# A change to a kernel

A Trainium2 kernel in raw Bass for eight cores. Each change is traced through the code before it is run; then its result is given, and at the end why.

## The inputs

From the reference program:

~~~python
D_MODEL = 1024
BATCH = 16
SEQ = 2048
DEPTH = 1
HEAD_DIM = 64
ROPE_DIM = HEAD_DIM // 4
ROPE_THETA = 500000.0
Q_BLOCK = 128
NSA_HEADS = 8
NSA_GROUPS = 2
NSA_HPG = NSA_HEADS // NSA_GROUPS
CMP_LEN = 32
CMP_STRIDE = 16
CMP_HIDDEN = 256
SLC_LEN = 64
SLC_TOPK = 8
WINDOW = 512
FORCE_BONUS = 1.0e4
DIFF_HEADS = 4
DIFF_V_DIM = 2 * HEAD_DIM
FFN_HIDDEN = ((8 * D_MODEL // 3 + 255) // 256) * 256
DEEPNORM_ALPHA = (2 * DEPTH) ** 0.25
DEEPNORM_BETA = (8 * DEPTH) ** -0.25
NEG = -1.0e30
LN_EPS = 1e-5
RMS_EPS = 1e-5
NSA_Q = NSA_HEADS * HEAD_DIM
NSA_KV = NSA_GROUPS * HEAD_DIM
DIFF_QK = DIFF_HEADS * 2 * HEAD_DIM
DIFF_V = DIFF_HEADS * DIFF_V_DIM
IN_WIDTHS = (NSA_Q, NSA_KV, NSA_KV, NSA_KV, NSA_KV, NSA_KV, NSA_KV, 3 * NSA_HEADS,
             DIFF_QK, DIFF_QK, DIFF_V, 2 * D_MODEL)
IN_IS_VALUE = (False, False, True, False, True, False, True, False, False, False, True, False)
def setup_inputs(seed: int = 0) -> dict:
    key = jax.random.key(seed)
    ks = jax.random.split(key, 20)
    D = D_MODEL
    beta = DEEPNORM_BETA
    def nrm(k, shape, scale):
        return jax.random.normal(k, shape, jnp.float32) * scale
    x = nrm(ks[0], (BATCH, SEQ, D), 1.0)
    in_keys = jax.random.split(ks[1], len(IN_WIDTHS))
    w_in = jnp.concatenate(
        [nrm(kk, (DEPTH, D, w), D ** -0.5 * (beta if is_v else 1.0))
         for kk, w, is_v in zip(in_keys, IN_WIDTHS, IN_IS_VALUE)], axis=-1)
    cmp_pe = nrm(ks[2], (DEPTH, 2, CMP_LEN, HEAD_DIM), 0.1)
    cmp_w1 = nrm(ks[3], (DEPTH, 2, CMP_LEN * HEAD_DIM, CMP_HIDDEN), (CMP_LEN * HEAD_DIM) ** -0.5)
    cmp_b1 = nrm(ks[4], (DEPTH, 2, CMP_HIDDEN), 0.01)
    cmp_w2 = nrm(ks[5], (DEPTH, 2, CMP_HIDDEN, HEAD_DIM), CMP_HIDDEN ** -0.5)
    diff_lambda = nrm(ks[6], (DEPTH, 4, HEAD_DIM), 0.1)
    diff_norm_g = 1.0 + nrm(ks[7], (DEPTH, DIFF_V_DIM), 0.01)
    w_branch_a = nrm(ks[8], (DEPTH, NSA_Q, D), NSA_Q ** -0.5 * beta)
    w_branch_b = nrm(ks[9], (DEPTH, DIFF_V, D), DIFF_V ** -0.5 * beta)
    w_o = nrm(ks[10], (DEPTH, D, D), D ** -0.5 * beta)
    ln1_g = 1.0 + nrm(ks[11], (DEPTH, D), 0.01)
    ln1_b = nrm(ks[12], (DEPTH, D), 0.01)
    w_gate_up = nrm(ks[13], (DEPTH, D, 2 * FFN_HIDDEN), D ** -0.5 * beta)
    w_down = nrm(ks[14], (DEPTH, FFN_HIDDEN, D), FFN_HIDDEN ** -0.5 * beta)
    ln2_g = 1.0 + nrm(ks[15], (DEPTH, D), 0.01)
    ln2_b = nrm(ks[16], (DEPTH, D), 0.01)
    return {"x": x, "w_in": w_in, "cmp_pe": cmp_pe, "cmp_w1": cmp_w1, "cmp_b1": cmp_b1,
            "cmp_w2": cmp_w2, "diff_lambda": diff_lambda, "diff_norm_g": diff_norm_g,
            "w_branch_a": w_branch_a, "w_branch_b": w_branch_b, "w_o": w_o,
            "ln1_g": ln1_g, "ln1_b": ln1_b, "w_gate_up": w_gate_up, "w_down": w_down,
            "ln2_g": ln2_g, "ln2_b": ln2_b}
~~~

## The kernel

This version passes the check below. Parts that the changes do not touch are left out, as marked.

~~~python
import itertools
import math
from contextlib import ExitStack
import numpy as np
import concourse.bass as bass
import concourse.mybir as mybir
from concourse.bass_utils import run_bass_kernel_spmd
F32 = mybir.dt.float32
BF16 = mybir.dt.bfloat16
AF = mybir.ActivationFunctionType
ALU = mybir.AluOpType
AX = mybir.AxisListType
SEQ = 2048
DM = 1024
NTT = 16
NQ = 4
# ... lines 17 to 19 left out
ALPHA = 2.0 ** 0.25
# ... lines 21 to 37 left out
def prep_shared(inp):
# ... lines 39 to 63 left out
    w1 = np.asarray(inp["cmp_w1"], np.float32)[0]
# ... lines 65 to 74 left out
    after = np.concatenate([pet[:, :, 1:], pet[:, :, :1]], axis=2)
# ... lines 76 to 85 left out
def make_consts():
# ... lines 87 to 92 left out
    half = 8
# ... lines 94 to 111 left out
    cs = np.arange(127)[:, None] * 16
# ... lines 113 to 120 left out
        tt = n * 128 + np.arange(128)
# ... lines 122 to 131 left out
IN_SHAPES = {
    "x": [NSEQ * SEQ, DM],
    "wn": [128, 8, 10 * 128], "wnv": [128, 8, 280],
    "wd": [128, 8, 10 * 128], "wdv": [128, 8, 512], "wgm": [128, 8, 2048],
    "wa": [128, 4, 1024], "wb": [128, 4, 1024], "wo": [128, 8, 1024],
    "wgu": [128, 8, NHC * 256], "wdn": [128, NHC, 1024],
    "w1": [4, 128, 16, 128], "w2k": [128, 2, 128], "w2v": [128, 2, 64], "b1": [128, 4], "pet": [128, 64],
    "dl": [128, 256], "ng": [128, 1],
    "ln1_g": [128, DM], "ln1_b": [128, DM], "ln2_g": [128, DM], "ln2_b": [128, DM],
# ... lines 141 to 145 left out
BASE = 16512
SHARED = {
    "npp": "proj projV cmp1 cmp2", "nap": "nqk npv selT yT",
    "dpp": "dproj dprojV", "dap": "dqk dpv dyT", "mgp": "gm0 gm1 bra brb", "wop": "wo hpose",
    "ffp": "ffg ffu dn", "npa": "un_a gt xh sgm",
# ... lines 151 to 157 stand in the diff
SEM_OF = {signal: sem for sem, signals in SHARED.items() for signal in signals.split()}
class Marks:
    def __init__(self, nc, es, known):
        self.nc, self.es, self.known = nc, es, known
        self.sems, self.count, self.values = {}, {}, {}
    def sem(self, signal):
        name = SEM_OF.get(signal, signal)
# ... lines 165 to 168 left out
    def tick(self, name, point, by=1):
        sem, of = self.sem(name), SEM_OF.get(name, name)
        self.count[of] += by
        self.values[name, point] = self.count[of]
        return sem, by
    def land(self, name, point):
        return self.tick(name, point, 16)
    def at(self, name, point):
        return self.sem(name), self.known.get((name, point), 1)
# ... lines 178 to 185 left out
UNITS = [(kind, j, tg) for kind, j in [("r", 0), ("r", 1), ("c", 0), ("c", 1)] + [("q", j) for j in range(4)]
         + [("k", 0), ("k", 1)] for tg in range(4)]
# ... lines 188 to 193 left out
def nsa_steps(s):
    units = [(s, g, Q) for g in range(2) for Q in range(NQ)]
    out = []
    def head_banks(u, hh):
        Q = u[2]
# ... lines 199 to 207 left out
    def add(segs, **more):
# ... lines 209 to 214 left out
    for i, u in enumerate(units):
        base = []
        for hh in range(4):
# ... lines 218 to 220 left out
            for j in range(0, len(banks), 2):
                segs = []
                for jj, bank in enumerate(banks[j:j + 2]):
                    off = 512 * jj
# ... lines 225 to 230 left out
        for j, (hh, last, segs) in enumerate(base):
            add(segs, unit=u, unit_starts=j == 0 and u[2] > 0)
# ... lines 233 to 236 left out
            out[n0 + 12]["selT"] = units[i + 1]
        ends = [n for n in range(n0, len(out)) for x in out[n]["segs"] if x[0] == "sel" and x[10]]
        out[ends[1] + 3]["yT"].append((u, 0))
        if i:
            out[n0 + 2]["yT"].append((units[i - 1], 1))
# ... lines 242 to 247 stand in the diff
    ends = []
    for H in range(4):
        for Q in range(NQ):
            d = [(4 * Q + o, 128 * o) for o in range(4)]
            every = [[(kb, 0, 0, False)] for kb in range(4 * Q)]
            every += [[(*d[0], 0, True)], [(*d[1], 0, True), (*d[3], 384, True)], [(*d[2], 0, True)]]
            for i, segs in enumerate(every):
                out.append({"segs": segs, "H": H, "Q": Q, "f": H * NQ + Q, "first": i == 0, "last": i == len(every) - 1,
                            "masked": segs[0][3], "width": max(off + 512 - c0 for kb, c0, off, m in segs),
                            "rms": None, "level": None, "turn": None})
            ends.append(len(out) - 1)
    for f, m in enumerate(ends[:-1]):
        out[m + 8]["rms"] = f
        out[m + 6]["level"] = f
        out[m + 8]["turn"] = f
    return out
def emit(nc, es, known):
    M = Marks(nc, es, known)
    tick, land, at = M.tick, M.land, M.at
    D = {n: nc.dram_tensor(n, shp, F32, kind="ExternalInput").ap() for n, shp in IN_SHAPES.items()}
    out_d = nc.dram_tensor("out", [NSEQ * SEQ, DM], F32, kind="ExternalOutput").ap()
    pe, act, dve, pool, sp = nc.tensor, nc.scalar, nc.vector, nc.gpsimd, nc.sync
    where = {}
    def region(name, lo, hi):
        where[name] = [BASE + int(lo * KB), BASE + int(hi * KB)]
    def place(reg, name, shape, dt):
        n = 4 if dt == F32 else 2
        for d_ in shape[1:]:
            n *= d_
        off = (where[reg][0] + 63) // 64 * 64
        assert off + n <= where[reg][1], (name, off + n - where[reg][1])
        where[reg][0] = off + n
        return nc.alloc_sbuf_tensor_at(name, shape, dt, offset=off, align_bytes=64).ap()
    ps = es.enter_context(nc.psum_tensor("ps", [128, 8, 512], F32))
    def pb(i):
        return ps[:, i, :]
# ... lines 284 to 362 left out
    region("dwv", 191, 199)
    wdv = place("dwv", "wdv", [128, 8, 512], BF16)
    region("dp", 117, 140)
# ... lines 366 to 368 left out
    region("da", 117, 147)
# ... lines 370 to 378 left out
    region("MT", 68, 100)
    MT = place("MT", "MT", [128, 8, SEQ], BF16)
    region("mg", 100, 117)
    sg0 = [place("mg", f"sg0{i}", [128, 512], BF16) for i in range(2)]
    sg1 = [place("mg", f"sg1{i}", [128, 512], BF16) for i in range(2)]
    t0_ = [place("mg", f"mt0{i}", [128, 512], F32) for i in range(2)]
    t1_ = [place("mg", f"mt1{i}", [128, 512], F32) for i in range(2)]
    region("mgw", 147, 164)
    region("mgv", 187, 195)
    WA = place("mgw", "WA", [128, 4, 1024], BF16)
    WB = place("mgw", "WB", [128, 4, 1024], BF16)
    mwbuf = [place("mgv", f"mwbuf{i}", [128, 8, 128], BF16) for i in range(4)]
    region("z2", 100, 164)
# ... lines 392 to 398 stand in the diff
    st6 = [place("wo1", f"st6{i}", [128, 2, 6], F32) for i in range(2)]
    mv = [place("wo1", f"mv{i}", [128, 2], F32) for i in range(4)]
# ... lines 401 to 421 stand in the diff
        return out_d[s * SEQ + tt * 128:s * SEQ + (tt + 1) * 128, :]
    def end_stage(eng, name, s, k):
        eng.drain().then_inc(*tick("end_" + name, (s, k)))
        for other in ("pe", "act", "dve", "pool", "sp"):
            if other != name:
                eng.wait_ge(*at("end_" + other, (s, k)))
    def proj(bank, w, tg, width=128):
        for k in range(8):
            mm = pe.matmul(pb(bank)[0:width, :], lhsT=w[:, k, :], rhs=xT[:, k, tg * 512:(tg + 1) * 512],
                           start=k == 0, stop=k == 7)
        return mm
    def x_load(s, tt):
        if tt >= 3:
            sp.wait_ge(*at("xb", (s, tt - 3)))
        sp.dma_start(out=xf[tt % 3][:], in_=x_rows(s, tt)).then_inc(*land(f"xf{tt % 3}", (s, tt)))
# ... lines 437 to 442 left out
    def x_cast(s, tt):
# ... lines 444 to 446 left out
        act.copy(out=xb[tt % 2][:], in_=xf[tt % 3][:]).then_inc(*tick("xb", (s, tt)))
    def x_keep(eng, s, tt, bank):
        eng.wait_ge(*at("xpose", (s, tt)))
        to, got = xT[:, :, tt * 128:(tt + 1) * 128], pbf(bank).rearrange("p (k t) -> p k t", k=8)
        if eng is act:
            act.copy(out=to, in_=got).then_inc(*tick("xT_a", (s, tt)))
# ... lines 453 to 455 left out
        for tt in range(NTT):
# ... lines 457 to 461 left out
        for tt in range(NTT):
# ... lines 463 to 465 left out
        for tt in range(NTT):
# ... lines 467 to 473 left out
        for tt in range(NTT):
            x_load(s, tt)
        end_stage(sp, "sp", s, "x")
    def np_weights(s, u):
        if u >= 4:
            pool.wait_ge(*at("proj", (s, 4 * (u - 4) + 3)))
        pool.dma_start(out=wbuf[u % 4][:], in_=D["wn"][:, :, u * 128:(u + 1) * 128],
                       max_dma_last_dim=2048).then_inc(*land(f"wbuf{u % 4}", (s, u)))
    def rotate(s, stage, n, p_, cs, a_, b_, to, done):
        key = (s, stage, n)
# ... lines 484 to 486 left out
        dve.tensor_tensor(out=b_[64:128, :], in0=p_[0:64, :], in1=ropes[0:64, cs], op=ALU.mult).then_inc(*tick(sig, key))
        dve.wait_ge(*at(sig, key))
        dve.tensor_tensor(out=to[:, cs], in0=a_[:], in1=b_[:], op=ALU.add).then_inc(*tick(done, (s, n)))
    def pe_np(s):
        for n in range(40):
            kind, j, tg = UNITS[n]
# ... lines 493 to 497 left out
            proj(n % 8, wbuf[n // 4 % 4], tg).then_inc(*tick("proj", (s, n)))
# ... lines 499 to 502 left out
        for it in range(4):
# ... lines 504 to 512 left out
        for tt in range(NTT):
# ... lines 514 to 538 left out
    def np_copies(eng, copy, who, s, n):
        kind, j, tg = UNITS[n]
# ... lines 541 to 543 left out
        if kind == "c":
            first = 1 if tg == 0 else 0
            copy(out=KC2[j][0:64, g, t0:t0 + 512], in_=p_[rows, :])
            copy(out=KC2[j][64:128, g, t0 + first - 1:t0 + 511], in_=p_[rows, first:512]).then_inc(*tick(who, (s, n)))
        else:
            copy(out=(KE, KW)[j][g][0:64, t0:t0 + 512], in_=p_[rows, :]).then_inc(*tick(who, (s, n)))
    def act_np(s):
        for n in range(40):
            kind, j, tg = UNITS[n]
            if kind == "q":
                act.wait_ge(*at("proj", (s, n)))
                act.copy(out=QU[j][:, tg * 512:(tg + 1) * 512], in_=pb(n % 8)).then_inc(*tick("un_a", (s, n)))
# ... lines 556 to 558 left out
        for tt in range(NTT):
# ... lines 560 to 573 left out
    def dve_np(s):
# ... lines 575 to 586 left out
        for n in range(40):
            kind, j, tg = UNITS[n]
            cs = slice(tg * 512, (tg + 1) * 512)
# ... lines 590 to 593 left out
            elif kind == "q":
                dve.wait_ge(*at("un_a", (s, n)))
                dve.tensor_copy(out=Tq[2 * j][0:64, cs], in_=p_[0:64, :])
                dve.tensor_copy(out=Tq[2 * j + 1][0:64, cs], in_=p_[64:128, :]).then_inc(*tick("un_v", (s, n)))
# ... lines 598 to 601 left out
        def gate(it):
            dve.wait_ge(*at("sgm", (s, it)))
            dve.tensor_tensor(out=gT[:, it].rearrange("p g j -> p (g j)"), in0=xh[it][:], in1=sgm[it % 2][:],
                              op=ALU.mult).then_inc(*tick("gT", (s, it)))
        for it in range(4):
            dve.wait_ge(*at("cmp1", (s, it)))
            dve.tensor_tensor(out=hb[it][:], in0=pb(4 + it)[:, 128:129], in1=b1[:, it:it + 1], op=ALU.add).then_inc(
                *tick("hb", (s, it)))
        for it in range(4):
# ... lines 611 to 614 left out
            dve.tensor_tensor(out=x2[i][:], in0=xh[it][:], in1=xh[it][:], op=ALU.mult).then_inc(*tick("x2", (s, it, 0)))
            dve.wait_ge(*at("x2", (s, it, 0)))
            dve.tensor_scalar(out=x2[i][:], in0=x2[i][:], scalar1=0.044715, scalar2=1.0, op0=ALU.mult,
                              op1=ALU.add).then_inc(*tick("x2", (s, it, 1)))
            dve.wait_ge(*at("x2", (s, it, 1)))
            dve.tensor_tensor(out=x2[i][:], in0=x2[i][:], in1=xh[it][:], op=ALU.mult).then_inc(*tick("x2", (s, it, 2)))
# ... lines 621 to 631 left out
    def pool_np(s):
# ... lines 633 to 636 left out
        for kv in range(2):
            for g in range(2):
                pool.dma_start(out=KC2[kv][:, g, SEQ:SEQ + 32], in_=D["pet"][:, 32 * kv:32 * kv + 32],
                               max_dma_last_dim=2048).then_inc(*land(f"pet{kv}", (s, g) if g == 0 else s))
        for it in range(2):
            pool.dma_start(out=w1h[it][:], in_=D["w1"][it], max_dma_last_dim=2048).then_inc(*land(f"w1h{it}", s))
        for u in range(4, 8):
            np_weights(s, u)
        for it in range(2, 4):
            pool.dma_start(out=w1h[it][:], in_=D["w1"][it], max_dma_last_dim=2048).then_inc(*land(f"w1h{it}", s))
        pool.wait_ge(*at("vones", (s, 0)))
        for g in range(2):
            pool.dma_start(out=VC[g][:, 64:97], in_=D["ovaug"], max_dma_last_dim=2048).then_inc(*land(f"ov{g}", s))
        for g in range(2):
            pool.dma_start(out=KE[g][64:96, :], in_=D["efull"], max_dma_last_dim=2048).then_inc(*land(f"ke{g}", s))
        pool.dma_start(out=wnv[:], in_=D["wnv"], max_dma_last_dim=2048).then_inc(*land("wnv", s))
        for u in range(8, 10):
            np_weights(s, u)
        pool.dma_start(out=w2k[:], in_=D["w2k"], max_dma_last_dim=2048).then_inc(*land("w2k", s))
        pool.dma_start(out=w2v[:], in_=D["w2v"], max_dma_last_dim=2048).then_inc(*land("w2v", s))
# ... lines 657 to 659 left out
    def sp_np(s):
        sp.dma_start(out=ropec[:], in_=D["ropec"]).then_inc(*land("ropec", s))
        sp.dma_start(out=ropes[:], in_=D["ropes"]).then_inc(*land("ropes", s))
        sp.dma_start(out=b1[:], in_=D["b1"]).then_inc(*land("b1", s))
        sp.dma_start(out=selvalid[:].rearrange("p n j -> p (n j)"), in_=D["selvalid"]).then_inc(*land("selvalid", s))
        sp.dma_start(out=seladdc[:].rearrange("p n j -> p (n j)"), in_=D["seladdc"]).then_inc(*land("seladdc", s))
# ... lines 666 to 672 left out
        for j in range(2):
            sp.wait_ge(*at("un_v", (s, 32 + 4 * j + 3)))
            sp.wait_ge(*at("un_a", (s, 32 + 4 * j + 3)))
            for g in range(2):
                to = (KE, KW)[j][g]
                for r in range(2):
                    i = 64 * r + 8 * (2 * j + g)
                    sp.dma_start(out=to[8 * r:8 * r + 8, :], in_=Rr[1][i:i + 8, :]).then_inc(*land("roped", (s, "k", j, g, r)))
# ... lines 681 to 785 left out
    def dve_na(s):
# ... lines 787 to 789 left out
        turn = itertools.count()
# ... lines 791 to 833 left out
        def masks(u):
            s_, g, Q = u
            cs = slice(Q * 512, (Q + 1) * 512)
# ... lines 837 to 884 left out
    def dp_weights(s, u):
        if u >= 4:
            pool.wait_ge(*at("dproj", (s, 4 * (u - 4) + 3)))
        pool.dma_start(out=dwbuf[u % 4][:], in_=D["wd"][:, :, u * 128:(u + 1) * 128],
                       max_dma_last_dim=2048).then_inc(*land(f"dwbuf{u % 4}", (s, u)))
# ... lines 890 to 899 left out
        for tt in range(NTT):
# ... lines 901 to 909 left out
    def dp_copy(eng, copy, s, n):
        j, tg = n // 4 - 2, n % 4
        eng.wait_ge(*at("dproj", (s, n)))
        copy(out=(QD if j < 4 else KD)[:, j % 4, tg * 512:(tg + 1) * 512], in_=pb(n % 8)).then_inc(*tick(dp_taker(n), (s, n)))
    def act_dp(s):
        for n in range(8, 40, 2):
            dp_copy(act, act.copy, s, n)
        for tt in range(1, NTT, 2):
            act.wait_ge(*at("dprojV", (s, tt)))
            act.copy(out=VD[:, tt, :, 0:128], in_=pb(tt % 8).rearrange("p (h e) -> p h e", h=4)).then_inc(
# ... lines 920 to 929 left out
        for tt in range(0, NTT, 2):
# ... lines 931 to 939 left out
        for i, to in enumerate((QD, KD)):
# ... lines 941 to 951 left out
    def pe_da(s):
        steps = diff_steps(s)
        def scores(n):
# ... lines 955 to 958 left out
            H, Q = st["H"], st["Q"]
# ... lines 960 to 981 left out
        def turn(f):
            pe.wait_ge(*at("dy", (s, f)))
            if f:
                pe.wait_ge(*at("yb", (s, f - 1)))
            for qb in range(4):
                mm = pe.transpose(out=pbf(7)[:, qb * 128:(qb + 1) * 128], in_=ydb[f % 2][:, qb, :], identity=ident[:])
            mm.then_inc(*tick("dyT", (s, f)))
# ... lines 989 to 1008 left out
    def pool_da(s):
# ... lines 1010 to 1012 left out
        for hf in range(2):
            pool.dma_start(out=WO[:, :, hf * 512:(hf + 1) * 512], in_=D["wo"][:, :, hf * 512:(hf + 1) * 512],
                           max_dma_last_dim=2048).then_inc(*land(f"wo{hf}", s))
        def root(f):
# ... lines 1017 to 1019 left out
            pool.tensor_scalar(out=rst4[f % 3][:], in0=ss4[f % 2][:], scalar1=128.0 * RMS_EPS, scalar2=None,
                               op0=ALU.add).then_inc(*tick("dsa", (s, f)))
# ... lines 1022 to 1037 left out
    def dve_da(s):
        steps = diff_steps(s)
        def close(f, n):
# ... lines 1041 to 1049 left out
            dve.tensor_scalar(out=l4[f % 2][:], in0=r8[f % 2][:, 4:8], scalar1=neglam[:, 0:1], scalar2=None,
                              op0=ALU.mult).then_inc(*tick("dsm", (s, f, 1)))
# ... lines 1052 to 1062 left out
            dve.tensor_tensor(out=sqd[:], in0=od[i_][:], in1=od[i_][:], op=ALU.mult).then_inc(*tick("dsm", (s, f, 3)))
# ... lines 1064 to 1066 left out
            dve.tensor_reduce(out=ss4[f % 2][:], in_=sqd[:], axis=AX.X, op=ALU.add).then_inc(*tick("dss", (s, f)))
            dve.wait_ge(*at("dss", (s, f)))
        def level(f):
# ... lines 1070 to 1072 left out
            dve.tensor_tensor(out=ydb[f % 2][:], in0=od[f % 3][:], in1=rst4[f % 3][:].unsqueeze(2).broadcast_to([128, 4, 128]),
                              op=ALU.mult).then_inc(*tick("dy", (s, f)))
            dve.wait_ge(*at("dy", (s, f)))
        def keep(f):
            H, Q = f // NQ, f % NQ
            dve.wait_ge(*at("dyT", (s, f)))
            dve.tensor_scalar(out=YB[:, H, Q * 512:(Q + 1) * 512], in0=pbf(7)[:, 0:512], scalar1=gcol[:, 0:1], scalar2=None,
                              op0=ALU.mult).then_inc(*tick("yb", (s, f)))
# ... lines 1081 to 1090 left out
    def sp_da(s):
        sp.dma_start(out=lng[:], in_=D["ln1_g"]).then_inc(*land("lng", s))
        end_stage(sp, "sp", s, "da")
    def mg_weights(s, m):
        for half in range(2):
# ... lines 1096 to 1099 left out
            pool.dma_start(out=mwbuf[u % 4][:], in_=D["wgm"][:, :, c0:c0 + 128], max_dma_last_dim=2048).then_inc(
                *land(f"mwbuf{u % 4}", (s, u)))
        pool.dma_start(out=WA[:, :, m * 128:(m + 1) * 128], in_=D["wa"][:, :, m * 128:(m + 1) * 128],
                       max_dma_last_dim=2048).then_inc(*land(f"mwbuf{2 * m % 4}", (s, "wab", m)))
        pool.dma_start(out=WB[:, :, m * 128:(m + 1) * 128], in_=D["wb"][:, :, m * 128:(m + 1) * 128],
                       max_dma_last_dim=2048).then_inc(*land(f"mwbuf{(2 * m + 1) % 4}", (s, "wab", m)))
    def pe_mg(s):
        for m in range(8):
            for half in range(2):
                pe.wait_ge(*at(f"mwbuf{(2 * m + half) % 4}", (s, "wab", m)))
            for tg in range(NQ):
                n = 4 * m + tg
                cs = slice(tg * 512, (tg + 1) * 512)
# ... lines 1113 to 1115 left out
                proj(b, mwbuf[2 * m % 4], tg).then_inc(*tick("gm0", (s, n)))
                if n >= 2:
                    pe.wait_ge(*at("sg1", (s, n - 2)))
                proj(b + 1, mwbuf[(2 * m + 1) % 4], tg).then_inc(*tick("gm1", (s, n)))
                if n >= 2:
                    pe.wait_ge(*at("mt0", (s, n - 2)))
                for kc in range(4):
                    mm = pe.matmul(pb(b + 2), lhsT=WA[:, kc, m * 128:(m + 1) * 128], rhs=YA[:, kc, cs], start=kc == 0,
                                   stop=kc == 3)
                mm.then_inc(*tick("bra", (s, n)))
                if n >= 2:
                    pe.wait_ge(*at("mt1", (s, n - 2)))
                for kc in range(4):
# ... lines 1129 to 1135 stand in the diff
            act.wait_ge(*at("gm0", (s, n)))
            if n >= 2:
                act.wait_ge(*at("mt1", (s, n - 2)))
# ... lines 1139 to 1145 stand in the diff
            cs = slice(tg * 512, (tg + 1) * 512)
            dve.wait_ge(*at("sg0", (s, n)))
            dve.wait_ge(*at("bra", (s, n)))
            if n >= 2:
                dve.wait_ge(*at("mtd", (s, n - 2)))
            dve.tensor_tensor(out=t0_[i][:], in0=pb(b + 2), in1=sg0[i][:], op=ALU.mult).then_inc(*tick("mt0", (s, n)))
            dve.wait_ge(*at("sg1", (s, n)))
            dve.wait_ge(*at("brb", (s, n)))
# ... lines 1154 to 1168 stand in the diff
        dve.wait_ge(*at("lnstat", (*key, 0)))
        dve.bn_aggr(out=mv_[:], in_=st6_[:]).then_inc(*tick("lnstat", (*key, 1)))
    def ln_factors(mv_, rstd_, key):
        pool.wait_ge(*at("lnstat", (*key, 1)))
        pool.tensor_scalar(out=rstd_[:, 0:1], in0=mv_[:, 1:2], scalar1=LN_EPS, scalar2=None, op0=ALU.add).then_inc(
            *tick("lnr", (*key, "e")))
        pool.wait_ge(*at("lnr", (*key, "e")))
        pool.tensor_tensor(out=rstd_[:, 0:1], in0=rstd_[:, 0:1], in1=mhalf[:, 0:1], op=ALU.pow).then_inc(
            *tick("lnr", (*key, 0)))
        pool.wait_ge(*at("lnr", (*key, 0)))
        pool.tensor_scalar(out=rstd_[:, 1:2], in0=mv_[:, 0:1], scalar1=-1.0, scalar2=rstd_[:, 0:1], op0=ALU.mult,
                           op1=ALU.mult).then_inc(*tick("lnr", (*key, 1)))
    def ln_level(z, rstd_, key):
        act.wait_ge(*at("lnr", (*key, 1)))
        act.activation(out=z, in_=z, func=AF.Identity, bias=rstd_[:, 1:2], scale=rstd_[:, 0:1]).then_inc(*tick("lnx", key))
    def ln_gain(z, g_, key):
        pool.wait_ge(*at("lnx", key))
        pool.tensor_tensor(out=z, in0=z, in1=g_[:], op=ALU.mult).then_inc(*tick("lng_p", key))
    def ln_shift(z, b_, to, key):
        dve.wait_ge(*at("lng_p", key))
        dve.tensor_tensor(out=to, in0=z, in1=b_[:], op=ALU.add).then_inc(*tick("lnh", key))
# ... lines 1190 to 1195 stand in the diff
            for k in range(8):
# ... lines 1197 to 1207 stand in the diff
                    for kc in range(8):
                        mm = pe.matmul(pb(b + hf), lhsT=MT[:, kc, tt * 128:(tt + 1) * 128],
                                       rhs=WO[:, kc, hf * 512:(hf + 1) * 512], start=kc == 0, stop=kc == 7)
# ... lines 1211 to 1217 stand in the diff
            if 2 <= tt < NTT + 2:
                t_ = tt - 2
# ... lines 1220 to 1273 stand in the diff
                pe.wait_ge(*at("xT_a", (s + 1, t_ - 2)))
            else:
# ... lines 1276 to 1301 stand in the diff
                b = 2 * (tt % ring)
# ... lines 1303 to 1309 stand in the diff
                    for jj in range(11):
                        mm = pe.matmul(pb(b + hf), lhsT=AT[:, jj, tt * 128:(tt + 1) * 128],
                                       rhs=WDN[:, jj, hf * 512:(hf + 1) * 512], start=jj == 0, stop=jj == 10)
                mm.then_inc(*tick("dn", (s, half, tt)))
                if half and s + 1 < NSEQ and tt >= 1:
                    next_x(tt - 1)
# ... lines 1316 to 1328 stand in the diff
                    act.wait_ge(*at("ffu", (s, 1, 43)))
                if tt < NTT:
                    x_cast(s + 1, tt)
# ... lines 1332 to 1353 stand in the diff
                                             op1=ALU.add).then_inc(*tick("z2", (s, half, tt)))
                else:
# ... lines 1356 to 1368 stand in the diff
            for jj in range(11):
                if half or jj >= 3:
                    ff_weights(s, 11 * half + jj)
# ... lines 1372 to 1377 stand in the diff
        if s + 1 < NSEQ:
            pool.wait_ge(*at("ffu", (s, 1, 43)))
            for u in range(4):
                np_weights(s + 1, u)
        pool.wait_ge(*at("flng", s))
        for tt in range(NTT + 1):
# ... lines 1384 to 1392 stand in the diff
            if s + 1 < NSEQ:
                if tt == 0:
                    for t_ in range(3):
                        x_load(s + 1, t_)
                if tt + 3 < NTT:
                    x_load(s + 1, tt + 3)
# ... lines 1399 to 1405 stand in the diff
    def pe_program():
        pe.wait_ge(*at("ident", 0))
        pe.wait_ge(*at("ones", 0))
        pe.wait_ge(*at("tri", 0))
# ... lines 1410 to 1432 left out
    def dve_program():
# ... lines 1434 to 1439 left out
        dve.tensor_tensor(out=dltmp[:, 64:128], in0=dl[:, 128:192], in1=dl[:, 192:256], op=ALU.mult).then_inc(
# ... lines 1441 to 1448 left out
        dve.tensor_scalar(out=gcol[:], in0=ng[:], scalar1=(1.0 - LAMBDA_INIT) * math.sqrt(128.0), scalar2=None, op0=ALU.mult).then_inc(
# ... lines 1450 to 1460 left out
    def pool_program():
        pool.dma_start(out=ident[:], in_=D["ident"], max_dma_last_dim=2048).then_inc(*land("ident", 0))
        pool.dma_start(out=ones[:], in_=D["ones"], max_dma_last_dim=2048).then_inc(*land("ones", 0))
        pool.dma_start(out=tri[:], in_=D["tri"], max_dma_last_dim=2048).then_inc(*land("tri", 0))
# ... lines 1465 to 1474 left out
    def sp_program():
        sp.dma_start(out=dl[:], in_=D["dl"]).then_inc(*land("dl", 0))
        sp.dma_start(out=ng[:], in_=D["ng"]).then_inc(*land("ng", 0))
# ... lines 1478 to 1509 left out
~~~

## The check

Each version is built for the chip and then run in the instruction-level simulator with its race detector on. The run must end, and the outputs must be finite and agree with the reference within bounds. A version can fail by a data race, a semaphore race, a deadlock, NaN or inf, wrong values, a read of memory that it has not written, or a refusal by the build. The simulator fills memory that was never written with NaN and refuses most reads of bytes that still belong to an earlier tile. The race detector takes semaphore waits and drains, with what follows from them, as order. Queue order serves between TensorE's matmuls and transposes, except in the row-tile case below; on another engine it does not order a compute instruction's write after an earlier compute instruction's read, whatever the distance. It also counts as data races, when nothing orders them, two engines on one PSUM bank and 32-partition quadrant, reads included; two matmuls from different row tiles of one tiling mode into one bank and quadrant; and two Pool instructions in which different Q7 cores both read or both write the same 16 partitions, the cores being counted from each operand's start partition. A wait on an engine's compute instruction covers its earlier compute instructions. Most reads of SBUF or PSUM bytes last written under another tensor's name are refused, padding included.

## Change 1, to the kernel above

~~~diff
--- before.py
+++ after.py
@@ -151,7 +151,7 @@
     "daa": "dexp", "dap_p": "dmask dsa dsd", "lnp": "lnr lng_p", "mga": "sg0 sg1", "woa": "hbf h1T lnsq lnx",
     "npv": "un_v nrot hb x2 gT", "nav": "nsm cev wev sev nsel maskv ybf ya",
     "dpa": "dun_a vd_a", "dpv": "dun_v drot vd_v", "dav": "dsm dfree dss dy yb", "mgv": "mt0 mt1 mtd", "lnv": "zt lnstat lnh z2 AT",
-    "xf0": "xf0 xt0", "xf1": "xf1 xt1", "xf2": "xf2 xt2", "w0": "wbuf0 dwbuf0 mwbuf0", "w1": "wbuf1 dwbuf1 mwbuf1",
+    "xf0": "xf0 xz0", "xf1": "xf1 xz1", "xf2": "xf2 xz2", "w0": "wbuf0 dwbuf0 mwbuf0", "w1": "wbuf1 dwbuf1 mwbuf1",
     "w2": "wbuf2 dwbuf2 mwbuf2", "w3": "wbuf3 dwbuf3 mwbuf3",
     "ln_g": "lng flng", "ln_b": "lnb flnb",
 }
@@ -242,6 +242,15 @@
     for n, st in enumerate(out):
         st["key"] = (s, n)
     return out
+FF_HEAD = [(0, 0), (1, 0), (0, 1), (1, 1), (0, 2), (1, 2), (2, 0), (2, 1), (2, 2), (0, 3), (1, 3), (2, 3)]
+FF_AFTER = [8, 9, 12, 13, 16, 17]
+def ff_tile(half, m):
+    if half:
+        return m // 4, m % 4, m % 3
+    jj, tg = FF_HEAD[m] if m < len(FF_HEAD) else (m // 4, m % 4)
+    return jj, tg, 2 if m < 4 else (m + 1) % 3
+def ff_last(half, jj):
+    return FF_HEAD.index((jj, 3)) if half == 0 and jj < 3 else 4 * jj + 3
 NDT = 6
 def diff_steps(s):
     out = []
@@ -392,7 +401,7 @@
     z2acc = place("z2", "z2acc", [128, NTT, DM], F32)
     region("h1", 4, 36)
     h1T = place("h1", "h1T", [128, 8, SEQ], BF16)
-    region("wo0", 36, 68)
+    region("wo0", 60, 64)
     region("wo1", 164, 187)
     WO = place("wo1", "WO", [128, 8, 1024], BF16)
     lng = place("wo1", "lng", [128, DM], F32)
@@ -401,21 +410,22 @@
     rstd = [place("wo1", f"rstd{i}", [128, 2], F32) for i in range(4)]
     region("wo2", 191, 195)
     lnb = place("wo2", "lnb", [128, DM], F32)
-    xt = [place("wo0", f"xt{i}", [128, DM], F32) for i in range(3)]
-    zt = [place("wo0", f"zt{i}", [128, DM], F32) for i in range(4)]
     hbf = [place("wo0", f"hbf{i}", [128, DM], BF16) for i in range(2)]
     region("ff0", 36, 88)
-    region("ff1", 164, 195)
+    region("ff1", 164, 186)
+    region("ff3", 187, 191)
     region("ff2", 195, 207.5)
     AT = place("ff0", "AT", [128, 11, SEQ], BF16)
     flng = place("ff0", "flng", [128, DM], F32)
     flnb = place("ff0", "flnb", [128, DM], F32)
     wgub = [place("ff2", f"wgub{i}", [128, 8, 256], BF16) for i in range(3)]
     WDN = place("ff1", "WDN", [128, 11, 1024], BF16)
-    sgt = [place("ff1", f"sgt{i}", [128, 512], BF16) for i in range(2)]
-    fst6 = [place("ff1", f"fst6{i}", [128, 2, 6], F32) for i in range(2)]
-    fmv = [place("ff1", f"fmv{i}", [128, 2], F32) for i in range(4)]
-    frstd = [place("ff1", f"frstd{i}", [128, 2], F32) for i in range(4)]
+    sgt = [place("ff3", f"sgt{i}", [128, 512], BF16) for i in range(2)]
+    fst6 = [place("ff3", f"fst6{i}", [128, 2, 6], F32) for i in range(2)]
+    fmv = [place("ff3", f"fmv{i}", [128, 2], F32) for i in range(4)]
+    frstd = [place("ff3", f"frstd{i}", [128, 2], F32) for i in range(4)]
+    def z(tt):
+        return z2acc[:, (tt + 3) % NTT, :]
     def x_rows(s, tt):
         return D["x"][s * SEQ + tt * 128:s * SEQ + (tt + 1) * 128, :]
     def out_rows(s, tt):
@@ -1129,7 +1139,6 @@
                     mm = pe.matmul(pb(b + 3), lhsT=WB[:, kc, m * 128:(m + 1) * 128], rhs=YB[:, kc, cs], start=kc == 0,
                                    stop=kc == 3)
                 mm.then_inc(*tick("brb", (s, n)))
-        end_stage(pe, "pe", s, "mg")
     def act_mg(s):
         for n in range(32):
             i, b = n % 2, 4 * (n % 2)
@@ -1139,7 +1148,6 @@
             act.activation(out=sg0[i][:], in_=pb(b), func=AF.Sigmoid).then_inc(*tick("sg0", (s, n)))
             act.wait_ge(*at("gm1", (s, n)))
             act.activation(out=sg1[i][:], in_=pb(b + 1), func=AF.Sigmoid).then_inc(*tick("sg1", (s, n)))
-        end_stage(act, "act", s, "mg")
     def dve_mg(s):
         for n in range(32):
             m, tg, i, b = n // 4, n % 4, n % 2, 4 * (n % 2)
@@ -1154,15 +1162,18 @@
             dve.tensor_tensor(out=t1_[i][:], in0=pb(b + 3), in1=sg1[i][:], op=ALU.mult).then_inc(*tick("mt1", (s, n)))
             dve.wait_ge(*at("mt1", (s, n)))
             dve.tensor_tensor(out=MT[:, m, cs], in0=t0_[i][:], in1=t1_[i][:], op=ALU.add).then_inc(*tick("mtd", (s, n)))
-        end_stage(dve, "dve", s, "mg")
     def pool_mg(s):
         for m in range(2, 8):
             mg_weights(s, m)
         for j in range(3):
             ff_weights(s, j)
-        end_stage(pool, "pool", s, "mg")
+    def z_load(s, tt):
+        if tt >= 4:
+            sp.wait_ge(*at(f"xz{tt % 4}", (s, tt - 4)))
+        sp.dma_start(out=z(tt), in_=x_rows(s, tt)).then_inc(*land(f"xz{tt % 4}", (s, tt)))
     def sp_mg(s):
-        end_stage(sp, "sp", s, "mg")
+        for tt in range(8):
+            z_load(s, tt)
     def ln_stats(z, st6_, mv_, key):
         dve.bn_stats(out=st6_[:, 0, :], in_=z[:, 0:512])
         dve.bn_stats(out=st6_[:, 1, :], in_=z[:, 512:1024]).then_inc(*tick("lnstat", (*key, 0)))
@@ -1190,6 +1201,8 @@
     def pe_wo(s):
         def turn(t_):
             i = t_ % 2
+            if t_ == 0:
+                pe.wait_ge(*at("mt1", (s, 31)))
             pe.wait_ge(*at("hbf", (s, t_)))
             if t_ >= 2:
                 pe.wait_ge(*at("h1T", (s, t_ - 2)))
@@ -1197,11 +1210,15 @@
                 mm = pe.transpose(out=pbf(6 + i)[:, k * 128:(k + 1) * 128], in_=hbf[i][:, k * 128:(k + 1) * 128],
                                   identity=ident[:])
             mm.then_inc(*tick("hpose", (s, t_)))
-        for tt in range(NTT + 3):
+        for tt in range(NTT + 2):
             if tt < NTT:
-                b = 2 * (tt % 3)
-                if tt >= 3:
-                    pe.wait_ge(*at("zt", (s, tt - 3)))
+                b = 2 * (tt % 2)
+                if tt >= 2:
+                    pe.wait_ge(*at("zt", (s, tt - 2)))
+                elif tt == 0:
+                    pe.wait_ge(*at("mt1", (s, 30)))
+                if tt % 4 == 0:
+                    pe.wait_ge(*at("mtd", (s, 28 + tt // 4)))
                 for hf in range(2):
                     if tt == 0:
                         pe.wait_ge(*at(f"wo{hf}", s))
@@ -1211,7 +1228,10 @@
                 mm.then_inc(*tick("wo", (s, tt)))
             if tt >= 3:
                 turn(tt - 3)
-        end_stage(pe, "pe", s, "wo")
+            if tt in FF_AFTER:
+                pe_ff_tile(s, 0, FF_AFTER.index(tt))
+        pe_ff_tile(s, 0, len(FF_AFTER))
+        turn(NTT - 1)
     def act_wo(s):
         for tt in range(NTT + 3):
             key = (s, "wo", tt)
@@ -1220,54 +1240,78 @@
                 act.wait_ge(*at("lnh", (s, "wo", t_)))
                 if t_ >= 2:
                     act.wait_ge(*at("hpose", (s, t_ - 2)))
-                act.copy(out=hbf[t_ % 2][:], in_=z2acc[:, t_, :]).then_inc(*tick("hbf", (s, t_)))
+                act.copy(out=hbf[t_ % 2][:], in_=z(t_)).then_inc(*tick("hbf", (s, t_)))
             if tt < NTT:
-                ln_level(zt[tt % 4][:], rstd[tt % 4], key)
+                ln_level(z(tt), rstd[tt % 4], key)
+            if tt == NTT + 2:
+                act_ff_tile(s, 0, len(FF_AFTER))
             if tt >= 3:
                 t_ = tt - 3
                 act.wait_ge(*at("hpose", (s, t_)))
                 act.copy(out=h1T[:, :, t_ * 128:(t_ + 1) * 128],
                          in_=pbf(6 + t_ % 2).rearrange("p (k t) -> p k t", k=8)).then_inc(*tick("h1T", (s, t_)))
-        end_stage(act, "act", s, "wo")
+            if tt in FF_AFTER:
+                act_ff_tile(s, 0, FF_AFTER.index(tt))
     def dve_wo(s):
         for tt in range(NTT + 2):
             key = (s, "wo", tt)
             if tt < NTT:
-                b = 2 * (tt % 3)
-                z = zt[tt % 4]
-                dve.wait_ge(*at(f"xt{tt % 3}", (s, tt)))
+                b = 2 * (tt % 2)
+                halves = z(tt).rearrange("p (a b) -> p a b", a=2)
+                dve.wait_ge(*at(f"xz{tt % 4}", (s, tt)))
                 dve.wait_ge(*at("wo", (s, tt)))
-                dve.scalar_tensor_tensor(out=z[:].rearrange("p (a b) -> p a b", a=2),
-                                         in0=xt[tt % 3][:].rearrange("p (a b) -> p a b", a=2), scalar=ALPHA,
-                                         in1=ps[:, b:b + 2, :], op0=ALU.mult, op1=ALU.add).then_inc(*tick("zt", (s, tt)))
+                dve.scalar_tensor_tensor(out=halves, in0=halves, scalar=ALPHA, in1=ps[:, b:b + 2, :], op0=ALU.mult,
+                                         op1=ALU.add).then_inc(*tick("zt", (s, tt)))
                 dve.wait_ge(*at("zt", (s, tt)))
-                ln_stats(z, st6[tt % 2], mv[tt % 4], key)
+                ln_stats(z(tt), st6[tt % 2], mv[tt % 4], key)
             if tt >= 2:
                 if tt == 2:
                     dve.wait_ge(*at("lnb", s))
-                ln_shift(zt[(tt - 2) % 4][:], lnb, z2acc[:, tt - 2, :], (s, "wo", tt - 2))
-        end_stage(dve, "dve", s, "wo")
+                ln_shift(z(tt - 2), lnb, z(tt - 2), (s, "wo", tt - 2))
+            if tt in FF_AFTER:
+                dve_ff_tile(s, 0, FF_AFTER.index(tt))
     def pool_wo(s):
         pool.wait_ge(*at("lng", s))
         for tt in range(NTT + 1):
             if tt < NTT:
                 ln_factors(mv[tt % 4], rstd[tt % 4], (s, "wo", tt))
             if tt:
-                ln_gain(zt[(tt - 1) % 4][:], lng, (s, "wo", tt - 1))
-        end_stage(pool, "pool", s, "wo")
+                ln_gain(z(tt - 1), lng, (s, "wo", tt - 1))
     def sp_wo(s):
-        for tt in range(NTT):
-            if tt >= 3:
-                sp.wait_ge(*at("zt", (s, tt - 3)))
-            sp.dma_start(out=xt[tt % 3][:], in_=x_rows(s, tt)).then_inc(*land(f"xt{tt % 3}", (s, tt)))
-            if tt == 0:
-                sp.dma_start(out=lnb[:], in_=D["ln1_b"]).then_inc(*land("lnb", s))
-        end_stage(sp, "sp", s, "wo")
+        sp.wait_ge(*at("brb", (s, 31)))
+        sp.dma_start(out=lnb[:], in_=D["ln1_b"]).then_inc(*land("lnb", s))
+        for tt in range(8, NTT):
+            if tt == 13:
+                sp.wait_ge(*at("mtd", (s, 31)))
+            z_load(s, tt)
     def ff_weights(s, j):
         if j >= 3:
-            pool.wait_ge(*at("ffu", (s, (j - 3) // 11, (j - 3) % 11 * 4 + 3)))
+            half, jj = divmod(j - 3, 11)
+            pool.wait_ge(*at("ffu", (s, half, ff_last(half, jj))))
         pool.dma_start(out=wgub[j % 3][:], in_=D["wgu"][:, :, j * 256:(j + 1) * 256],
                        max_dma_last_dim=2048).then_inc(*land(f"wgub{j % 3}", (s, j)))
+    def pe_ff_tile(s, half, m):
+        jj, tg, pair = ff_tile(half, m)
+        j, b, cs = 11 * half + jj, 2 * pair, slice(tg * 512, (tg + 1) * 512)
+        before = {1: 0, 2: 1, 3: 2, 4: 3}.get(m, m - 3) if half == 0 else m - 3
+        if tg == 0:
+            pe.wait_ge(*at(f"wgub{j % 3}", (s, j)))
+        if half == 0 and m < len(FF_HEAD):
+            pe.wait_ge(*at("h1T", (s, 4 * tg + 3)))
+        if half and m < 3:
+            pe.wait_ge(*at("z2", (s, 0, 12 + m)))
+        elif half == 0 and m in (5, 6):
+            pe.wait_ge(*at("zt", (s, 9 + m)))
+        elif before >= 0:
+            pe.wait_ge(*at("sgt", (s, half, before)))
+        for k in range(8):
+            mm = pe.matmul(pb(b), lhsT=wgub[j % 3][:, k, 0:128], rhs=h1T[:, k, cs], start=k == 0, stop=k == 7)
+        mm.then_inc(*tick("ffg", (s, half, m)))
+        if before >= 0 and not (half == 0 and m in (5, 6)):
+            pe.wait_ge(*at("AT", (s, half, before)))
+        for k in range(8):
+            mm = pe.matmul(pb(b + 1), lhsT=wgub[j % 3][:, k, 128:256], rhs=h1T[:, k, cs], start=k == 0, stop=k == 7)
+        mm.then_inc(*tick("ffu", (s, half, m)))
     def pe_ff(s):
         def next_x(t_):
             if t_ >= 2:
@@ -1276,26 +1320,8 @@
                 pe.wait_ge(*at("z2", (s, 0, NTT - 1)))
             x_turn(s + 1, t_, 6 + t_ % 2)
         for half in range(2):
-            for jj in range(11):
-                j = 11 * half + jj
-                pe.wait_ge(*at(f"wgub{j % 3}", (s, j)))
-                for tg in range(NQ):
-                    n = 4 * jj + tg
-                    cs = slice(tg * 512, (tg + 1) * 512)
-                    b = 2 * (n % 3)
-                    if n >= 3:
-                        pe.wait_ge(*at("sgt", (s, half, n - 3)))
-                    elif half:
-                        pe.wait_ge(*at("z2", (s, 0, 12 + n)))
-                    for k in range(8):
-                        mm = pe.matmul(pb(b), lhsT=wgub[j % 3][:, k, 0:128], rhs=h1T[:, k, cs], start=k == 0, stop=k == 7)
-                    mm.then_inc(*tick("ffg", (s, half, n)))
-                    if n >= 3:
-                        pe.wait_ge(*at("AT", (s, half, n - 3)))
-                    for k in range(8):
-                        mm = pe.matmul(pb(b + 1), lhsT=wgub[j % 3][:, k, 128:256], rhs=h1T[:, k, cs], start=k == 0,
-                                       stop=k == 7)
-                    mm.then_inc(*tick("ffu", (s, half, n)))
+            for m in range(0 if half else len(FF_AFTER) + 1, 44):
+                pe_ff_tile(s, half, m)
             pe.wait_ge(*at("wdn", (s, half, 10)))
             ring = 4 - half
             for tt in range(NTT):
@@ -1303,7 +1329,7 @@
                 if tt % 4 == 0:
                     pe.wait_ge(*at("AT", (s, half, 40 + tt // 4)))
                 if tt < 3:
-                    pe.wait_ge(*at("AT", (s, half, 41 + (tt + 1) % 3)))
+                    pe.wait_ge(*at("AT", (s, half, 41 + (tt + half) % 3)))
                 elif tt >= ring:
                     pe.wait_ge(*at("z2", (s, half, tt - ring)))
                 for hf in range(2):
@@ -1316,13 +1342,16 @@
         if s + 1 < NSEQ:
             next_x(NTT - 1)
         end_stage(pe, "pe", s, "ff")
+    def act_ff_tile(s, half, m):
+        b = 2 * ff_tile(half, m)[2]
+        act.wait_ge(*at("ffg", (s, half, m)))
+        if m >= 2:
+            act.wait_ge(*at("AT", (s, half, m - 2)))
+        act.activation(out=sgt[m % 2][:], in_=pb(b), func=AF.Silu).then_inc(*tick("sgt", (s, half, m)))
     def act_ff(s):
         for half in range(2):
-            for n in range(44):
-                act.wait_ge(*at("ffg", (s, half, n)))
-                if n >= 2:
-                    act.wait_ge(*at("AT", (s, half, n - 2)))
-                act.activation(out=sgt[n % 2][:], in_=pb(2 * (n % 3)), func=AF.Silu).then_inc(*tick("sgt", (s, half, n)))
+            for m in range(0 if half else len(FF_AFTER) + 1, 44):
+                act_ff_tile(s, half, m)
         for tt in range(NTT + 2):
             if s + 1 < NSEQ:
                 if tt == 0:
@@ -1332,22 +1361,23 @@
                 if tt >= 2:
                     x_keep(act, s + 1, tt - 2, 6 + tt % 2)
             if tt < NTT:
-                ln_level(z2acc[:, tt, :], frstd[tt % 4], (s, "ff", tt))
+                ln_level(z(tt), frstd[tt % 4], (s, "ff", tt))
         end_stage(act, "act", s, "ff")
+    def dve_ff_tile(s, half, m):
+        jj, tg, pair = ff_tile(half, m)
+        dve.wait_ge(*at("sgt", (s, half, m)))
+        dve.wait_ge(*at("ffu", (s, half, m)))
+        if half:
+            dve.wait_ge(*at("dn", (s, 0, 4 * tg + 3)))
+        dve.tensor_tensor(out=AT[:, jj, tg * 512:(tg + 1) * 512], in0=pb(2 * pair + 1), in1=sgt[m % 2][:],
+                          op=ALU.mult).then_inc(*tick("AT", (s, half, m)))
     def dve_ff(s):
         for half in range(2):
-            for n in range(44):
-                jj, tg = n // 4, n % 4
-                dve.wait_ge(*at("sgt", (s, half, n)))
-                dve.wait_ge(*at("ffu", (s, half, n)))
-                if half:
-                    dve.wait_ge(*at("dn", (s, 0, 4 * tg + 3)))
-                dve.tensor_tensor(out=AT[:, jj, tg * 512:(tg + 1) * 512], in0=pb(2 * (n % 3) + 1), in1=sgt[n % 2][:],
-                                  op=ALU.mult).then_inc(*tick("AT", (s, half, n)))
+            for m in range(0 if half else len(FF_AFTER), 44):
+                dve_ff_tile(s, half, m)
             for tt in range(NTT):
                 b = 2 * (tt % (4 - half))
-                z = z2acc[:, tt, :]
-                halves = z.rearrange("p (a b) -> p a b", a=2)
+                halves = z(tt).rearrange("p (a b) -> p a b", a=2)
                 dve.wait_ge(*at("dn", (s, half, tt)))
                 if half == 0:
                     dve.scalar_tensor_tensor(out=halves, in0=halves, scalar=ALPHA, in1=ps[:, b:b + 2, :], op0=ALU.mult,
@@ -1356,13 +1386,13 @@
                     dve.tensor_tensor(out=halves, in0=ps[:, b:b + 2, :], in1=halves, op=ALU.add).then_inc(
                         *tick("z2", (s, half, tt)))
                     dve.wait_ge(*at("z2", (s, half, tt)))
-                    ln_stats(z, fst6[tt % 2], fmv[tt % 4], (s, "ff", tt))
+                    ln_stats(z(tt), fst6[tt % 2], fmv[tt % 4], (s, "ff", tt))
                     if tt >= 2:
-                        ln_shift(z2acc[:, tt - 2, :], flnb, z2acc[:, tt - 2, :], (s, "ff", tt - 2))
+                        ln_shift(z(tt - 2), flnb, z(tt - 2), (s, "ff", tt - 2))
                     else:
                         dve.wait_ge(*at("flnb", s))
         for tt in (NTT - 2, NTT - 1):
-            ln_shift(z2acc[:, tt, :], flnb, z2acc[:, tt, :], (s, "ff", tt))
+            ln_shift(z(tt), flnb, z(tt), (s, "ff", tt))
         end_stage(dve, "dve", s, "ff")
     def pool_ff(s):
         for half in range(2):
@@ -1372,6 +1402,9 @@
                 if jj == 2:
                     if half:
                         pool.wait_ge(*at("dn", (s, 0, NTT - 1)))
+                    else:
+                        pool.wait_ge(*at("wo", (s, NTT - 1)))
+                        pool.wait_ge(*at("lng_p", (s, "wo", NTT - 1)))
                     for j2 in range(11):
                         pool.dma_start(out=WDN[:, j2, :], in_=D["wdn"][:, 11 * half + j2, :],
                                        max_dma_last_dim=2048).then_inc(*land("wdn", (s, half, j2)))
@@ -1384,9 +1417,10 @@
             if tt < NTT:
                 ln_factors(fmv[tt % 4], frstd[tt % 4], (s, "ff", tt))
             if tt:
-                ln_gain(z2acc[:, tt - 1, :], flng, (s, "ff", tt - 1))
+                ln_gain(z(tt - 1), flng, (s, "ff", tt - 1))
         end_stage(pool, "pool", s, "ff")
     def sp_ff(s):
+        sp.wait_ge(*at("wo", (s, NTT - 1)))
         sp.dma_start(out=flng[:], in_=D["ln2_g"]).then_inc(*land("flng", s))
         sp.dma_start(out=flnb[:], in_=D["ln2_b"]).then_inc(*land("flnb", s))
         for tt in range(NTT):
@@ -1399,7 +1433,7 @@
             sp.wait_ge(*at("lnh", (s, "ff", tt)))
             if tt >= 2:
                 sp.wait_ge(*at(f"out{tt % 2}", (s, tt - 2)))
-            sp.dma_start(out=out_rows(s, tt), in_=z2acc[:, tt, :]).then_inc(*land(f"out{tt % 2}", (s, tt)))
+            sp.dma_start(out=out_rows(s, tt), in_=z(tt)).then_inc(*land(f"out{tt % 2}", (s, tt)))
         sp.wait_ge(*at("out0", (s, NTT - 2)))
         sp.wait_ge(*at("out1", (s, NTT - 1)))
         end_stage(sp, "sp", s, "ff")
~~~

### Trace

1. The hunks in order.
   - SHARED: `xt0..2` become `xz0..2` on semaphores `xf0..2`. `xz3` gets its own.
   - New FF_HEAD, FF_AFTER, ff_tile and ff_last: order and PSUM pair of the feed-forward tiles.
   - Regions: wo0 becomes 60..64 (hbf). xt and zt go. ff1 is 164..186 (WDN) and ff3 is 187..191 (sgt, fst6, fmv, frstd). `z(tt)` is z2acc slot (tt+3)%16.
   - mg: all five `end_stage` calls go, and sp_mg loads x for tt 0..7 into z.
   - wo: ring of 2 bank pairs, in-place z, tiles 0..6 interleaved, all `end_stage` calls gone, and x loads 8..15 on SP.
   - ff: tile functions, new waits before WDN and before flng, and z() in place of z2acc indices.

2. Space. hbf is 2 x 2 KiB in 4 KiB. WDN is 11 x 2048 B = 22528 B = 22 KiB, exactly 164..186. ff3 takes 2048 B of sgt plus under 1 KiB of small tiles in 4 KiB. BASE = 16512 is a multiple of 64, so whole-KiB starts lose nothing to alignment. All fit.

3. z against the merge buffers. Do early x loads overwrite live data? sg0, sg1, t0 and t1 take 2+2+4+4 KiB, 100..112. z(0) is slot 3, 112..116, and z(7) ends at 144. WA and WB lie at 147..163. z(8) is slot 11, 144..148, and SP has passed `sp.wait_ge(*at("brb", (s, 31)))` by then. z(13) is slot 0, and `if tt == 13: sp.wait_ge(*at("mtd", (s, 31)))` comes first. The diff buffers at 117..147 ended with stage da. Closed.

4. lnb at 191..195 lies on mwbuf2 and mwbuf3. Its load follows brb 31, and TensorE's earlier gm1 reads are covered by that wait. sgt at 187..189 lies on mwbuf0, and ACT writes it only after `ffg` 0, which comes later on TensorE. Closed.

5. PSUM in wo. Trip 0 uses banks 0,1 after mt1 30, trip 1 banks 2,3 under the same wait. Trip 2 waits for zt 0 and trip 15 for zt 13. Tiles 0..4 use pair 2 (banks 4,5), and bank 4 was freed by mt1 31, which `turn(0)` awaits. Tile 5 has pair (5+1)%3 = 0 and waits for zt 14, the last user of banks 0,1. Tile 6 has pair 1 and waits for zt 15. Tile 7 has pair 2, before = 4, also pair 2. Transposes keep 6 and 7. In the down product, half 0 ends with tiles 41, 42, 43 on pairs 0, 1, 2, and `41 + (tt + half) % 3` gives 41, 42, 43. Half 1 has pairs 2, 0, 1 and gives 42, 43, 41. Correct.

6. MT. Trip tt reads columns of tg = tt//4 over all m, and waits for mtd 28+tt//4 at tt = 0, 4, 8, 12. That covers earlier m on VectorE.

7. Is there a deadlock in the interleave? At tt=8 TensorE does wo 8, turn(5), tile 0, which needs h1T 3. ACT wrote that at its trip 6. ACT takes tile 0 after h1T 5, and DVE after its trip 8. At the end TensorE does turn(14), tile 5, tile 6, turn(15). ACT at trip 17 copies hbf 15 (lnh 15 precedes tile 5 on DVE), then h1T 14, then tile 5. At trip 18 it does tile 6, then h1T 15. DVE takes tile 6 first in dve_ff, whose range starts at 6. The orders agree.

8. wgub reuse. j=3 waits for ffu at FF_HEAD.index((0,3)) = 9, and jj=0's tiles are 0, 2, 4, 9. jj=1 and 2 end at 10 and 11. Correct.

9. WDN overlaps WO, lng, st6, mv and rstd. Pool waits for wo 15 and lng_p 15. The latter follows lnx 15, hence lnr and lnstat. AT jj 6 overlaps hbf, but tile 24 follows turn(15) on TensorE. flng and flnb at 80..88 overlap MT and await wo 15. Closed.

10. The removed `end_stage(sp, "sp", s, "wo")` also ordered the shared semaphores. `"xf2": "xf2 xz2"` puts x loads of the next sequence on the semaphore of the z loads. Can two of them be outstanding at once? Within wo, `z_load` waits for `xz{tt%4}` of tt-4, so each semaphore has one load in flight. The last ones are xz0: 12, xz1: 13, xz2: 14, xz3: 15. SP never waits for these itself.

11. After z_load(15), SP enters sp_ff: `sp.wait_ge(*at("wo", (s, NTT - 1)))`, two loads on ln_g and ln_b, then at tt=0 `for t_ in range(3): x_load(s + 1, t_)`. x_load waits only `if tt >= 3`. So with a next sequence on the core (the batch of 16 over eight cores gives two), x_load(s+1, 0..2) add 16 to xf0, xf1, xf2 with only wo 15 in front.

12. What does wo 15 imply? On TensorE it comes after `pe.wait_ge(*at("zt", (s, 13)))`. zt 13 follows DVE's waits for xz0 at 12 and xz1 at 13, so those two semaphores are settled. DVE's wait `xz2` (s, 14) stands after zt 13 in its own stream. Does anything earlier on TensorE need DVE's trip 14? Before wo 15 stand turn(11), needing lnh 11 from DVE trip 13, and tile 3, needing AT 2 from DVE trip 12. turn(12) comes after wo 15. None does.

13. So the increment from x_load(s+1, 2) is not ordered after z_load(14)'s landing or DVE's wait on it. If that wait's value is V, the semaphore stands at V-16 when both are in flight, and either load's increments can bring it to V. The Trainium skill's DMA page warns of exactly this: two DMAs in flight on one semaphore let the later one's engine completions fill the count of the earlier. Queue order on SP does not order their landing.

14. Does another wait close it? ln_g and ln_b loads carry no wait, xz3 is separate, and `z_load(15)` waits only for xz3 11. The earlier form had the wo barrier in front, after DVE had taken xt2 14. Nothing printed replaces it for slot 2.

15. Weighing. Banks, buffers and issue orders close; the open place is semaphore xf2 at the passage from wo to ff of the first sequence. It follows from missing order and so does not hang on timing; the likely report is a semaphore race. Stale z data in tile 14 would be only a possible consequence. The forecast is a failure by semaphore race.

Verdict before the run: it fails with a semaphore race (chance of passing: 8 in 100).

### Result

The version failed with a semaphore race.

~~~text
SemaphoreRace: SP (I-32177) increments semaphore 160:s_xf2 from 144 to 160 and is not ordered after DVE (I-26347)'s wait for it >= 144, which can be met by SP (I-32169) (incremented it to 144) and also by this update: on hardware the wait may pass after either.
~~~

## Trying a fix

Step 13 found it: I-26347 is DVE's wait for `xz2` (s, 14), value 144; I-32169 is `z_load(s, 14)`, I-32177 `x_load(s + 1, 2)`, reaching 160. SP must wait for that z landing first; slots 0 and 1 are already covered by step 12.

~~~diff
--- before.py
+++ after.py
@@ -1427,4 +1427,5 @@
             if s + 1 < NSEQ:
                 if tt == 0:
+                    sp.wait_ge(*at("xz2", (s, 14)))
                     for t_ in range(3):
                         x_load(s + 1, t_)
~~~

SP now passes 144 on `s_xf2` before adding the next 16, so that increment follows every increment DVE's wait counted, which is safe even if DVE has not waited yet. SP issued the awaited load itself, so no cycle arises, and no count or byte changes. The remaining risk is a second fault later in the run, in the feed-forward stage or the second sequence, whose buffer placements are partly left out. A pass is likely. Chance of passing: 84 in 100.

The patched version passed the check.

The pass confirms the cure: SP waits for z load 14's full count before adding to `xf2`, and no second fault appeared; the patched version was not run on a chip. The one added wait also holds x loads 0 and 1 of the next sequence, which were already ordered, behind z load 14. Nothing of the change is taken back.

## Why change 1 failed

The settled rule for a wait for at least a count: an increment that it did not count is safe when ordered after the wait, or after the increments that the wait counted, and races only when ordered after neither. Before the change, `end_stage(sp, "sp", s, "wo")` gave the first order; the new SP wait gives the second.

A chip could be harmed (not run): the Trainium skill's DMA page says a later DMA's early engine completions can fill an earlier one's count, here letting VectorE read tile 14 before it has landed.

The trace in hindsight. The forecast was right, and by the real cause. Steps 10 to 13 decided it, and they hold.

Step 11 rested on two sequences per core, `NSEQ` being left out; the message's increment past 144 fits that. Step 3 took the other engines' `end_stage` signals of stage da on trust, their lines being left out. Step 15's stale tile 14 was only a possible consequence. The patched version passes with the bank, buffer and interleave code that steps 2 to 9 closed unchanged.

To carry over. When a stage barrier is removed, list each DMA semaphore that the next stage's loads reuse, and check that the first new load is ordered after the consumer's wait on the last old one, or after that old load's full count, not merely after an earlier trip of that consumer.
